# A change to a kernel

A Trainium2 kernel in Tile. Each change is traced through the code before it is run; then its result is given, and at the end why.

## The inputs

From the reference program:

~~~python
D_MODEL = 2048
BATCH = 1
SEQ = 256
DEPTH = 2
N_MIXERS = 2
N_GDN_LAYERS = (DEPTH + 1) // 2
N_DSA_LAYERS = DEPTH // 2
GDN_QK_HEADS = 16
GDN_V_HEADS = 32
GDN_DK = 128
GDN_DV = 128
GDN_CONV = 4
GDN_CHUNK = 64
GDN_QK_W = GDN_QK_HEADS * GDN_DK
GDN_V_W = GDN_V_HEADS * GDN_DV
GDN_IN_W = 2 * GDN_QK_W + 2 * GDN_V_W + 2 * GDN_V_HEADS
DSA_HEADS = 16
DSA_KV_HEADS = 4
DSA_GROUP = DSA_HEADS // DSA_KV_HEADS
DSA_DH = 128
IDX_HEADS = 16
IDX_DIM = 128
TOPK_MAX = 256
Q_BLOCK = 128
DSA_IN_W = DSA_HEADS * DSA_DH + 2 * DSA_KV_HEADS * DSA_DH + IDX_HEADS * IDX_DIM + IDX_DIM + IDX_HEADS
N_BUCKETS = 32
MAX_DISTANCE = 128
D_FF = 5120
FFN_CONV = 3
PLE_DIM = 256
DN_ALPHA = (2.0 * DEPTH) ** 0.25
DN_BETA = (8.0 * DEPTH) ** -0.25
LN_EPS = 1e-5
RMS_EPS = 1e-6
kernel_name = "hybrid_gdn_dsa_convglu_deepnorm"
~~~

The reference program's inputs, by name, type and shape:

~~~text
x: float32 [1, 256, 2048]
p: float32 [2, 1, 256, 256]
gdn_w_in: float32 [1, 2048, 12352]
gdn_conv_w: float32 [1, 4, 8192]
gdn_a_log: float32 [1, 32]
gdn_dt_bias: float32 [1, 32]
gdn_norm_g: float32 [1, 128]
gdn_w_o: float32 [1, 4096, 2048]
dsa_w_in: float32 [1, 2048, 5264]
dsa_kidx_ln_g: float32 [1, 128]
dsa_kidx_ln_b: float32 [1, 128]
dsa_w_o: float32 [1, 2048, 2048]
rel_bias: float32 [32, 16]
ln1_g: float32 [2, 2048]
ln1_b: float32 [2, 2048]
ffn_w_gate: float32 [2, 2048, 5120]
ffn_w_up: float32 [2, 2048, 5120]
ffn_conv_w: float32 [2, 3, 5120]
ffn_w_down: float32 [2, 5120, 2048]
ln2_g: float32 [2, 2048]
ln2_b: float32 [2, 2048]
ple_w_proj: float32 [2, 256, 2048]
ple_w_gate: float32 [2, 2048, 2048]
~~~

## The kernel

This version passes the check below. Parts that the changes do not touch are left out, as marked.

~~~python
import math
from contextlib import ExitStack
import numpy as np
import concourse.bass as bass
from concourse import mybir
F32 = mybir.dt.float32
F32R = mybir.dt.float32r
I32 = mybir.dt.int32
AF = mybir.ActivationFunctionType
ALU = mybir.AluOpType
PSUM = bass.MemoryType.PSUM
DRAM = bass.MemoryType.DRAM
P = 128
S = 256
D = 2048
KT = D // P
D_FF = 5120
ALPHA = 4.0 ** 0.25
LN_EPS = 1e-5
RMS_EPS = 1e-6
BIG = 3.0e38
SENT = -3.4e38
NR = 383
W_AHEAD = 1000
C_IDENT, C_TRI, C_QMIN, C_CMIN, C_CAUSAL, C_XINIT, C_ONES = 0, 128, 256, 384, 512, 640, 896
N_CONST = 1024
def constants():
# ... lines 28 to 43 left out
    b = np.where(d < 16, d, np.minimum(large, 31))
    return c, (np.arange(32)[:, None] == b[None, :]).astype(np.float32)
def bcast(ap, n, axis):
    dims = [list(x) for x in ap.ap]
    dims.insert(axis, [0, n])
    return bass.AP(tensor=ap.tensor, offset=ap.offset, ap=dims)
class Trunk:
    def __init__(self, nc, tc, ctx, t):
        self.nc, self.tc, self.t = nc, tc, t
        pool = lambda **k: ctx.enter_context(tc.tile_pool(**k))
        self.const = pool(name="const", bufs=1)
        self.hl = pool(name="hl", bufs=3)
# ... lines 56 to 58 left out
        self.wp = pool(name="wp", bufs=3, side="right")
        self.mm = pool(name="mm", bufs=4, space=PSUM)
        self.sp = pool(name="sp", bufs=2, space=PSUM)
        self.dr = pool(name="dr", bufs=2, space=DRAM)
        self.ident = self.const.tile([P, P], F32, tag="ident", name="ident")
        nc.sync.dma_start(out=self.ident, in_=t["cst"][:, C_IDENT:C_IDENT + P])
        cst = self.cst = self.cp.tile([P, N_CONST - P], F32, tag="cst", name="cst")
        self.tri = cst[:, C_TRI - P:C_TRI - P + P]
# ... lines 67 to 71 left out
        self.xT = self.xtp.tile([P, KT, 2, S], F32R, tag="xT", name="xT")
        self.behind, self.first = [], ()
    def after(self, ins, to, sync=False):
        kind = mybir.DependencyClass.Sync if sync else mybir.DependencyClass.NoSync
        self.tc.add_manual_dep(ins.ins, to.ins.name, mybir.DependencyInfo(kind, mybir.DependencyReason.DATA),
                               reason="order")
    def weights(self, src, rows, nk, *cols):
        nc = self.nc
        shape = [P, nk, sum(n for _, n in cols)]
        raw = self.wp.tile(shape, F32, tag="raw", name="raw")
        o = 0
        for c0, n in cols:
            nc.sync.dma_start(out=raw[:, :, o:o + n],
                              in_=src[rows:rows + nk * P, c0:c0 + n].rearrange("(k p) n -> p k n", p=P))
            o += n
        hi = self.hl.tile(shape, F32R, tag="hi", name="hi")
        lo = self.hl.tile(shape, F32R, tag="lo", name="lo")
        with self.tc.high_priority(offset=W_AHEAD):
            act = nc.scalar.activation(hi, raw, AF.Copy)
            ins = nc.vector.tensor_tensor(lo, raw, hi.bitcast(F32), op=ALU.subtract)
        if self.behind:
            self.after(ins, self.behind.pop())
        if self.first:
            for y, to in zip((act, ins), self.first):
                self.after(y, to)
            self.first = ()
        return hi, lo
    def gemm_t_steps(self, src, c0, n, x, done, kt=KT):
        nc = self.nc
        for c in range(c0, c0 + n, 256):
            w = min(256, c0 + n - c)
            nt = [(o, min(P, w - o)) for o in range(0, w, P)]
            ps = [self.mm.tile([P, 512], F32, tag="mm", name="mm_ps") for _ in nt]
            nk = 1024 // w
            for k0 in range(0, kt, nk):
                hi, lo = self.weights(src, k0 * P, nk, (c, w))
                for k in range(nk):
                    for (o, m), q in zip(nt, ps):
                        nc.tensor.matmul(q[:m, :], hi[:, k, o:o + m], x[:, k0 + k].rearrange("p a b -> p (a b)"),
                                         start=k0 + k == 0, stop=False)
                for k in range(nk):
                    for (o, m), q in zip(nt, ps):
                        self.tail = nc.tensor.matmul(q[:m, S:], lo[:, k, o:o + m], x[:, k0 + k, 0, :],
                                                     start=False, stop=k0 + k == kt - 1)
                if k0 + nk < kt:
                    yield
            for (o, m), q in zip(nt, ps):
                done((c - c0 + o) // P, q[:m, :])
            yield
    def gemm_steps(self, src, c0, n, x, kt, done, also=()):
        nc = self.nc
        cols = ((c0, n), *also)
        n = sum(m for _, m in cols)
        ps = [self.mm.tile([P, 512], F32, tag="mm", name="b_ps") for _ in range(2)]
        nk = min(1 << (1024 // n).bit_length() - 1, kt)
        for k0 in range(0, kt, nk):
            m = min(nk, kt - k0)
            hi, lo = self.weights(src, k0 * P, m, *cols)
            for halves in (range(2),) if k0 + m < kt else ((0,), (1,)):
                for k in range(m):
                    for a in halves:
# ... lines 133 to 135 left out
                for k in range(m):
                    for a in halves:
                        self.last = nc.tensor.matmul(ps[a][:, :n], x(k0 + k)[:, 0, a * P:(a + 1) * P], lo[:, k, :],
                                                     start=False, stop=k0 + k == kt - 1)
                if k0 + m == kt:
                    done(a, ps[a][:, :n])
            yield
    def parted(self, pool, name, n):
        a = self.big.tile([P, 32, 2, S], F32R, tag="big", name=name + "A")
        b = pool.tile([P, n - 32, 2, S], F32R, tag=name + "B", name=name + "B") if n > 32 else None
        return lambda k: a[:, k] if k < 32 else b[:, k - 32]
    @staticmethod
    def go_(*steps):
        steps = list(steps)
        while steps:
            steps = [g for g in steps if next(g, steps) is not steps]
    def gemm_t(self, *args):
        self.go_(self.gemm_t_steps(*args))
    def gemm(self, *args):
        self.go_(self.gemm_steps(*args))
    def fold(self, pool, out, ps):
        nc = self.nc
        m = ps.shape[0]
        t = pool.tile([P, S], F32, tag="fold", name="fold", bufs=2)
        nc.scalar.activation(t[:m], ps[:, S:], AF.Copy)
        nc.vector.tensor_tensor(out, ps[:, :S], t[:m], op=ALU.add)
    def split(self, hi, lo, src):
        return (self.nc.scalar.activation(hi, src, AF.Copy),
                self.nc.vector.tensor_tensor(lo, src, hi.bitcast(F32), op=ALU.subtract))
    def to_xT(self, xT, x, a, k0, to=None):
        ps = self.sp.tile([P, 4, P], F32, tag="sp", name="t_ps")
        for k in range(4):
            self.turned = self.nc.tensor.transpose(ps[:, k], x[:, k * P:(k + 1) * P], self.ident)
            if to is not None:
                self.after(self.turned, to)
        return self.split(xT[:, k0:k0 + 4, 0, a * P:(a + 1) * P], xT[:, k0:k0 + 4, 1, a * P:(a + 1) * P], ps)
    def rows(self, pool, src, n, tag, bufs=1, start=None):
        r = pool.tile([P, n], F32, tag=tag, name=tag, bufs=bufs)
        ins = self.nc.gpsimd.dma_start(out=r, in_=bass.AP(tensor=src.tensor, offset=src.offset, ap=[[0, P], [1, n]]))
        if start is not None:
            self.after(ins, start, sync=True)
        return r
    def columns(self, pool, srcs, tag):
        nc = self.nc
        n = sum(x.shape[0] for x in srcs)
        r = pool.tile([n, P], F32, tag=tag + "_r", name=tag + "_r")
# ... lines 182 to 185 left out
        ps = self.sp.tile([P, n], F32, tag="sp", name="col_ps")
        nc.tensor.transpose(ps, r, self.ident[:n, :n])
        c = pool.tile([P, n], F32, tag=tag, name=tag)
        nc.vector.tensor_copy(c, ps)
        return c
    def residual(self, xb, ps, st):
        self.nc.vector.scalar_tensor_tensor(xb, xb, ALPHA, ps, op0=ALU.mult, op1=ALU.add)
        self.nc.vector.bn_stats(st, xb)
    def moments(self, pool, st, eps):
        nc = self.nc
        mv = pool.tile([P, 2], F32, tag="mv", name="mv", bufs=4)
        nc.vector.bn_aggr(mv, st)
        nc.vector.tensor_scalar(mv[:, 1:2], mv[:, 1:2], eps, None, op0=ALU.add)
        return mv[:, 0:1], self.rsqrt(pool, mv[:, 1:2], 1)
    def rsqrt(self, pool, z, n):
        nc = self.nc
        y = pool.tile([P, n], F32, tag=f"rs{n}", name=f"rs{n}", bufs=4)
        t = pool.tile([P, n], F32, tag=f"rt{n}", name=f"rt{n}", bufs=2)
# ... lines 204 to 207 left out
        for _ in range(3):
            nc.vector.tensor_tensor(t, y, y, op=ALU.mult)
            nc.vector.tensor_tensor(t, t, z, op=ALU.mult)
            nc.vector.scalar_tensor_tensor(y, t, 1.5, y, op0=ALU.add, op1=ALU.mult)
        return y
    def layer_norm(self, pool, st, g, b, gb, copies):
        nc, x, xT = self.nc, self.x, self.xT
        with self.tc.high_priority():
            mv = pool.tile([P, 2, 2], F32, tag="lmv", name="lmv")
            z = pool.tile([P, 2], F32, tag="lz", name="lz")
# ... lines 218 to 221 left out
            nm = pool.tile([P, 1], F32, tag="lnm", name="lnm")
            nc.vector.scalar_tensor_tensor(nm, mv[:, 1, 0:1], -1.0, r[:, 1:2], op0=ALU.mult, op1=ALU.mult)
            parts = []
            for k0 in range(0, KT, 2):
                n = 2 if k0 < 4 else 0 if k0 % 4 else 4
                if n:
                    x0, x1 = (x[:, a, k0 * P:(k0 + n) * P] for a in range(2))
                    dve = nc.vector.tensor_scalar(x0, x0, mv[:, 0, 0:1], r[:, 0:1], op0=ALU.subtract, op1=ALU.mult)
                    act = nc.scalar.activation(x1, x1, AF.Identity, scale=r[:, 1:2], bias=nm)
                    if k0 >= 4:
                        self.after(act, parts[k0 // 4 - 1])
                    if not k0:
                        self.behind = [dve] * 2
                        for c in copies:
                            self.after(c, act)
                ps = self.sp.tile([P, 2, S], F32, tag="bk" if k0 % 4 else "sp", name="n_ps")
# ... lines 238 to 242 left out
                xb = pool.tile([P, 2, S], F32, tag="xb", name="xb", bufs=2)
                for k in range(2):
                    gk, bk = gb[:, k0 + k:k0 + k + 1], gb[:, KT + k0 + k:KT + k0 + k + 1]
                    ins = nc.scalar.activation(xb[:, k], ps[:, k], AF.Identity, scale=gk, bias=bk)
                parts.append(ins)
                hi, lo = (xT[:, k0:k0 + 2, j] for j in range(2))
                nc.vector.tensor_copy(hi, xb)
                nc.vector.tensor_tensor(lo, xb, hi.bitcast(F32), op=ALU.subtract)
        def affine(pool, nb, start, bufs=1):
            cs = slice(nb * 512, (nb + 1) * 512)
            gr, br = (self.rows(pool, r[cs], 512, k, bufs, start) for r, k in ((g, "lng"), (b, "lnb")))
            def apply():
                for a in range(2):
                    nc.vector.tensor_tensor(x[:, a, cs], x[:, a, cs], gr, op=ALU.mult)
                    nc.vector.tensor_tensor(x[:, a, cs], x[:, a, cs], br, op=ALU.add)
            return apply
        return affine
    def gdn_gates(self, pool, w, gk):
        nc, t = self.nc, self.t
        ab, dt, al, gr = w[:64, 0:S], w[:, 256:288], w[:, 288:320], w[:64, 320:448]
        self.gemm_t(t["gdn_w_in"], 12288, 64, self.xT, lambda n, ps: self.fold(pool, ab, ps))
        self.after(nc.scalar.activation(al, al, AF.Exp), self.halves[0])
        ps = self.sp.tile([P, 2, 64], F32, tag="sp", name="ab_ps")
        for a in range(2):
            nc.tensor.transpose(ps[:, a], ab[:, a * P:(a + 1) * P], self.ident[:64, :64])
        x, e, s, s2, q, g = (
            w[:, o:o + 64].rearrange("p (a h) -> p a h", a=2) for o in range(448, 832, 64))
        nc.vector.tensor_tensor(x, ps[:, :, 0:32], bcast(dt, 2, 1), op=ALU.add)
        nc.vector.scalar_tensor_tensor(e, x, -1.0, x, op0=ALU.mult, op1=ALU.max)
        nc.scalar.activation(e, e, AF.Exp, scale=-1.0)
        nc.vector.tensor_scalar(s, e, 2.0, None, op0=ALU.add)
        nc.vector.reciprocal(s, s)
        nc.vector.tensor_tensor(s, s, e, op=ALU.mult)
        nc.vector.tensor_tensor(s2, s, s, op=ALU.mult)
        nc.vector.tensor_scalar(q, s2, 1.0 / 17, None, op0=ALU.mult)
        for m in (15, 13, 11, 9, 7, 5, 3):
            nc.vector.scalar_tensor_tensor(q, q, 1.0 / m, s2, op0=ALU.add, op1=ALU.mult)
        nc.vector.scalar_tensor_tensor(q, q, 1.0, s, op0=ALU.add, op1=ALU.mult)
        nc.vector.tensor_scalar(x, x, 0.0, None, op0=ALU.max)
        nc.vector.scalar_tensor_tensor(x, q, 2.0, x, op0=ALU.mult, op1=ALU.add)
        nc.vector.scalar_tensor_tensor(g, x, -1.0, bcast(al, 2, 1), op0=ALU.mult, op1=ALU.mult)
        self.beta = gk.tile([P, 2, 32], F32, tag="beta", name="beta")
        nc.scalar.activation(self.beta, ps[:, :, 32:64], AF.Exp, scale=-1.0)
        nc.vector.tensor_scalar(self.beta, self.beta, 1.0, None, op0=ALU.add)
        nc.vector.reciprocal(self.beta, self.beta)
        self.gc = gk.tile([P, 2, 32], F32, tag="gc", name="gc")
        self.gout = gk.tile([P, 32], F32, tag="go", name="go")
        g64 = g.rearrange("p a h -> p (a h)")
        pc = self.sp.tile([P, 256], F32, tag="sp", name="gc_ps")
        nc.tensor.matmul(pc[:, 0:64], self.tri, g64, start=True, stop=True)
        nc.tensor.matmul(pc[:, 64:96], self.ones, g[:, 0], start=True, stop=True)
        nc.tensor.matmul(pc[:64, 128:256], g64, self.tri, start=True, stop=True)
        nc.vector.tensor_copy(self.gc.rearrange("p a h -> p (a h)"), pc[:, 0:64])
        nc.vector.tensor_tensor(self.gout, pc[:, 64:96], self.gc[:, 0], op=ALU.subtract)
        nc.vector.tensor_copy(gr, pc[:64, 128:256])
        self.grow = self.dr.tile([64, P], F32, tag="grow", name="grow", bufs=1)
        nc.gpsimd.dma_start(out=self.grow, in_=gr)
    def gdn(self, ahead):
        nc, tc, t = self.nc, self.tc, self.t
        oT = self.oT = self.big.tile([P, 32, 2, S], F32R, tag="big", name="oT")
        with tc.tile_pool(name="gk", bufs=1) as gk, tc.tile_pool(name="gw", bufs=1) as pool:
            cw = gk.tile([P, 4, 64], F32, tag="cw", name="cw")
            ng = gk.tile([P, 1], F32, tag="ng", name="ng")
            xs = [pool.tile([P, 2, 512], F32, tag=k, name="x_in") for k in ("v", "vt", "zs", "u")]
            cr = pool.tile([64, 4, P], F32, tag="ld", name="cr")
            w = pool.tile([P, 1024], F32, tag="L", name="gates")
            def load(nb, to=None):
                for a in range(2):
                    nc.sync.dma_start(out=xs[nb][:, a], in_=t["x"][a * P:(a + 1) * P, nb * 512:(nb + 1) * 512])
                for a in range(2):
                    self.halves = self.to_xT(self.xT, xs[nb][:, a], a, nb * 4, to)
                later = {0: [(w[:, 256 + 32 * i:288 + 32 * i], bass.AP(tensor=t[k].tensor, offset=t[k].offset,
                                                                       ap=[[0, P], [1, 32]]))
                             for i, k in enumerate(("gdn_dt_bias", "gdn_a_log"))],
                         1: [(cr, t["gdn_conv_w"].rearrange("k (n c) -> n k c", c=P)), (self.cst, t["cst"][:, P:]),
                             (ng, t["gdn_norm_g"].rearrange("(p o) -> p o", o=1))]}.get(nb, ())
                for out, src in later:
                    self.after(nc.gpsimd.dma_start(out=out, in_=src), self.turned, sync=True)
            def taps(to):
                nc.gpsimd.tensor_scalar(ng, ng, 0.5, None, op0=ALU.mult)
                ps = self.sp.tile([P, 4, 64], F32, tag="sp", name="cw_ps")
                for k in range(4):
                    self.after(nc.tensor.transpose(ps[:, k], cr[:, k], self.ident[:64, :64]), to)
                nc.vector.tensor_copy(cw, ps)
            self.gdn_groups(pool, gk, cw, ng, oT, load, taps, lambda: self.gdn_gates(pool, w, gk), ahead)
    def gdn_groups(self, pool, gk, cw, ng, oT, load, taps, gates, ahead):
        nc, t = self.nc, self.t
        w_in = t["gdn_w_in"]
        pm = pool.tile([P, 8, P], F32, tag="pm", name="pm")
        nc.gpsimd.memset(pm, 0.0)
        W = pool.tile([P, 2, 4, P], F32, tag="W", name="W")
        nc.gpsimd.memset(W, 0.0)
        pads = [pool.tile([P, 3 + S], F32, tag=f"pd{i}", name=f"pd{i}") for i in range(2)]
        for pd in pads:
            nc.gpsimd.memset(pd[:, 0:3], 0.0)
        h4 = range(4)
        five = lambda ap: ap.rearrange("p (j r) t -> p j r t", r=2)
        def conv(n0, out):
            def done(n, ps):
                pd = pads[n % 2]
                self.fold(pool, pd[:, 3:], ps)
                ac = pool.tile([P, S], F32, tag="ac", name="ac", bufs=2)
                w = cw[:, :, n0 + n]
                nc.scalar.activation(ac, pd[:, 3:], AF.Identity, scale=w[:, 3:4])
                for k in (2, 1, 0):
                    nc.vector.scalar_tensor_tensor(ac, pd[:, k:k + S], w[:, k:k + 1], ac, op0=ALU.mult, op1=ALU.add)
                o = out(n)
                nc.scalar.activation(o, ac, AF.Tanh, scale=0.5)
                nc.vector.scalar_tensor_tensor(o, o, 1.0, ac, op0=ALU.add, op1=ALU.mult)
            return done
        def decays(s):
            g = s["g"]
            dm = s["qd"] = pool.tile([P, 2, 4, P], F32, tag="qd", name="qd", bufs=2)
            nc.sync.dma_start(out=dm, in_=bass.AP(tensor=self.grow.tensor, offset=self.grow.offset + 4 * g * P,
                                                    ap=[[0, P], [32 * P, 2], [1, 4 * P]]))
            do = s["qo"] = pool.tile([P, 4, P], F32, tag="qo", name="qo", bufs=2)
            L = s["L"] = pool.tile([P, 2, 4, P], F32, tag="L", name="L")
            for h in h4:
                nc.scalar.activation(do[:, h], dm[:, 1, h], AF.Exp, bias=self.gout[:, 4 * g + h:4 * g + h + 1])
            for a in range(2):
                for h in h4:
                    gc = self.gc[:, a, 4 * g + h:4 * g + h + 1]
                    nc.vector.tensor_scalar(L[:, a, h], dm[:, a, h], gc, 0.0, op0=ALU.subtract, op1=ALU.max)
                    nc.vector.scalar_tensor_tensor(dm[:, a, h], dm[:, a, h], gc, self.qmin, op0=ALU.subtract, op1=ALU.min)
                nc.scalar.activation(L[:, a], L[:, a], AF.Exp, scale=-1.0)
                nc.scalar.activation(dm[:, a], dm[:, a], AF.Exp)
        def keys(g, rest=()):
            s = {"g": g}
            q = s["q"] = pool.tile([P, 2, S], F32, tag="q", name="q")
            k = s["k"] = pool.tile([P, 2, S], F32, tag="k", name="k")
            steps = (self.gemm_t_steps(w_in, 2048 + 256 * g, 256, self.xT, conv(16 + 2 * g, lambda n: k[:, n])),
                     self.gemm_t_steps(w_in, 256 * g, 256, self.xT, conv(2 * g, lambda n: q[:, n])))
            if not g:
                for nb in range(4):
                    load(nb, self.tail if nb else None)
                    if nb:
                        next(steps[1])
                    if nb == 3:
                        taps(self.tail)
                    self.first = self.halves
                    next(steps[0])
                next(steps[1])
                gates()
            for x in steps:
                for _ in x:
                    if rest:
                        rest.pop(0)()
            return s
        def sums(s):
            g = s["g"]
            pss = self.sp.tile([P, 8], F32, tag="sp", name="ss_ps")
            for i, y in enumerate((s["k"], s["q"])):
                sq = pool.tile([P, 2, S], F32, tag="y0", name="sq")
                nc.scalar.activation(sq, y, AF.Square)
                for h in range(2):
                    for a in range(2):
                        nc.tensor.matmul(pss[:, 4 * i + 2 * h + a:][:, 0:1], sq[:, h, a * P:(a + 1) * P],
                                         self.ones[:, 0:1], start=True, stop=True)
            small = lambda tag, *shape: pool.tile([P, *shape], F32, tag=tag, name=tag, bufs=2)
# ... lines 402 to 407 left out
            nc.vector.tensor_scalar(wq.rearrange("p h a -> p (h a)"), ss[:, 4:8], RMS_EPS * 128.0, None, op0=ALU.mult)
            jar = lambda ap: bcast(ap.rearrange("p (j a) -> p a j", a=2), 2, 3)
            beta = self.beta[:, :, 4 * g:4 * g + 4].rearrange("p a (j r) -> p a j r", r=2)
            nc.vector.tensor_tensor(c, beta, jar(ik), op=ALU.mult)
# ... lines 412 to 414 left out
        def blocks(s):
            g, q, k, c, dm, L = (s[x] for x in ("g", "q", "k", "c", "qd", "L"))
            def gram(y):
                p1 = self.sp.tile([P, 2, S], F32, tag="sp", name="g1_ps")
                p2 = self.sp.tile([P, 2, P], F32, tag="sp", name="g2_ps")
                for j in range(2):
                    nc.tensor.matmul(p1[:, j], k[:, j, 0:P], y[:, j], start=True, stop=True)
                    nc.tensor.matmul(p2[:, j], k[:, j, P:S], y[:, j, P:S], start=True, stop=True)
                return p1, p2
            p1, p2 = gram(k)
            for a, ps in enumerate((p1, p2)):
                for h in h4:
                    nc.vector.scalar_tensor_tensor(L[:, a, h], ps[:, h // 2, 0:P], c[:, a, h // 2, h % 2:h % 2 + 1],
                                                   L[:, a, h], op0=ALU.mult, op1=ALU.mult)
            lt = self.dr.tile([8, 4, 32, 32], F32, tag="lt", name="lt")
            for b in range(4):
                nc.sync.dma_start(out=lt[:, b].rearrange("q i j -> i q j"),
                                    in_=L[32 * b:32 * b + 32, :, :, 32 * b:32 * b + 32].rearrange("p a h j -> p (a h) j"))
            ld = s["ld"] = pool.tile([P, 32, 32], F32, tag="ld", name="ld")
            nc.sync.dma_start(out=ld, in_=bass.AP(tensor=lt.tensor, offset=lt.offset, ap=[[0, 4], [1024, 32], [1, 1024]]))
            n21 = s["n21"] = pool.tile([P, 4, P], F32, tag="n21", name="n21", bufs=2)
            nc.vector.tensor_tensor(five(n21), bcast(p1[:, :, P:S], 2, 2), five(s["qo"]), op=ALU.mult)
            p1, p2 = gram(q)
            for a, ps in enumerate((p1, p2)):
                nc.vector.tensor_tensor(five(dm[:, a]), bcast(ps[:, :, 0:P], 2, 2), five(dm[:, a]), op=ALU.mult)
            nc.vector.tensor_tensor(five(s["qo"]), bcast(p1[:, :, P:S], 2, 2), five(s["qo"]), op=ALU.mult)
        def substitute(s):
            ld = s["ld"]
            xi = pool.tile([P, 8, 32], F32, tag="xi", name="xi", bufs=2)
            tmp = pool.tile([P, 8, 32], F32, tag="xt", name="xt", bufs=2)
            nc.gpsimd.tensor_copy(xi, self.xinit.rearrange("p (c j) -> p c j", c=8))
            for i in range(31):
                w, m = 31 - i, i // 4 + 1
                nc.gpsimd.tensor_tensor(tmp[:, :m, :w], bcast(ld[:, i + 1:, i], m, 1),
                                        xi[:, :m, i:i + 1].to_broadcast([P, m, w]), op=ALU.mult)
                nc.gpsimd.tensor_tensor(xi[:, :m, i + 1:], xi[:, :m, i + 1:], tmp[:, :m, :w], op=ALU.subtract)
            tt = s["tt"] = self.dr.tile([8, 4, 8, 4, 32], F32, tag="tt", name="tt")
            for e in range(4):
                nc.gpsimd.dma_start(out=tt[:, :, :, e].rearrange("q b c j -> (q b) c j"), in_=xi[32 * e:32 * e + 32])
        def mul(lhs, rhs, ps=None, start=None):
            ps = ps if ps is not None else self.sp.tile([P, 4, P], F32, tag="bk", name="s_ps")
            for h in h4:
                ins = nc.tensor.matmul(ps[:, h], lhs[:, h], rhs[:, h], start=True, stop=True)
                if start is not None and not h:
                    self.after(ins, start, sync=True)
            return ps
        def inverses(s):
            for b in range(4):
                nc.gpsimd.dma_start(out=pm[32 * b:32 * b + 32, :, 32 * b:32 * b + 32],
                                    in_=s["tt"][:, b].rearrange("q c e j -> (c e) q j"))
            for a in range(2):
                ps = self.sp.tile([P, 4, 96], F32, tag="bk", name="w_ps")
                mul(s["L"][:, a], pm[:, 4 * a:4 * a + 4, 32:], ps)
                for b in (1, 2, 3):
                    nc.scalar.activation(W[:32 * b, a, :, 32 * b:32 * b + 32], ps[:32 * b, :, 32 * b - 32:32 * b], AF.Copy)
        def values(s):
            g, sv = s["g"], s["sv"]
            v = pool.tile([P, 4, S], F32, tag="v", name="v")
            self.gemm_t(w_in, 4096 + 512 * g, 512, self.xT, conv(32 + 4 * g, lambda n: v[:, n]))
            vt = s["vt"] = pool.tile([P, 2, 4, P], F32, tag="vt", name="vt")
            def turn(a):
                ps = self.sp.tile([P, 4, P], F32, tag="sp", name="v_ps")
                for h in h4:
                    nc.tensor.transpose(ps[:, h], v[:, h, a * P:(a + 1) * P], self.ident)
                for h in h4:
                    nc.scalar.activation(vt[:, a, h], ps[:, h], AF.Identity, scale=sv[:, a, h // 2, h % 2:h % 2 + 1])
            return [lambda: turn(0), lambda: turn(1)]
        def zgate(s, rest):
            zs = s["zs"] = pool.tile([P, 2, 512], F32, tag="zs", name="zs")
            def done(a, ps):
                nc.scalar.activation(zs[:, a], ps, AF.Tanh, scale=0.5)
                nc.vector.scalar_tensor_tensor(zs[:, a], zs[:, a], 1.0, ps, op0=ALU.add, op1=ALU.mult)
            for j, _ in enumerate(self.gemm_steps(w_in, 8192 + 512 * s["g"], 512, lambda k: self.xT[:, k], KT, done)):
                if j > 2 and rest:
                    rest.pop(0)()
        def solve(s):
            vt = s["vt"]
            u = s["u"] = pool.tile([P, 2, 4, P], F32, tag="u", name="u")
            for a in range(2):
                rhs = vt[:, a]
                if a:
                    ps = mul(s["n21"], u[:, 0])
                    for h in h4:
                        ins = nc.vector.scalar_tensor_tensor(rhs[:, h], ps[:, h], s["nc1"][:, h:h + 1], rhs[:, h],
                                                             op0=ALU.mult, op1=ALU.add)
                y0 = pool.tile([P, 4, P], F32, tag="y0", name="y0")
                nc.scalar.activation(y0, mul(pm[:, 4 * a:4 * a + 4], rhs, start=ins if a else None), AF.Copy)
                y = y0
                for i in range(3):
                    ps = mul(W[:, a], y)
                    y = u[:, a] if i == 2 else pool.tile([P, 4, P], F32, tag="y", name="y", bufs=2)
                    nc.vector.tensor_tensor(y, y0, ps, op=ALU.subtract)
        def outputs(s):
            g, u = s["g"], s["u"]
            ss = pool.tile([P, 2, 2, 2], F32, tag="oss", name="oss", bufs=2)
            f = pool.tile([P, 2, 2, 2], F32, tag="of", name="of", bufs=2)
            parts = []
            for a in range(2):
                ps = self.sp.tile([P, 4, P], F32, tag="bk", name="o_ps")
                for h in h4:
                    if a:
                        nc.tensor.matmul(ps[:, h], s["qo"][:, h], u[:, 0, h], start=True, stop=False)
                    nc.tensor.matmul(ps[:, h], s["qd"][:, a, h], u[:, a, h], start=not a, stop=True)
                sq = pool.tile([P, P], F32, tag="sqs", name="sqs")
                for h in h4:
                    nc.scalar.activation(sq, ps[:, h], AF.Square, accum_out=ss[:, a, h // 2, h % 2:h % 2 + 1])
                nc.vector.scalar_tensor_tensor(f[:, a], ss[:, a], 1.0 / 128, bcast(s["wq"][:, :, a], 2, 2),
# ... lines 522 to 524 left out
            def gate(a):
                ot = pool.tile([P, 4, P], F32, tag="y", name="ot", bufs=2)
                for h in h4:
                    ins = nc.vector.scalar_tensor_tensor(ot[:, h], parts[a][:, h], fa[:, 4 * a + h:4 * a + h + 1],
                                                         s["zs"][:, a, h * P:(h + 1) * P], op0=ALU.mult, op1=ALU.mult)
                def turn():
                    ps = self.sp.tile([P, 4, P], F32, tag="bk", name="ot_ps")
                    for h in h4:
                        t = nc.tensor.transpose(ps[:, h], ot[:, h], self.ident)
                        if not h:
                            self.after(t, ins, sync=True)
                    hi = oT[:, 4 * g:4 * g + 4, 0, a * P:(a + 1) * P]
                    lo = oT[:, 4 * g:4 * g + 4, 1, a * P:(a + 1) * P]
                    nc.scalar.activation(hi, ps, AF.Identity, scale=ng)
                    nc.vector.scalar_tensor_tensor(lo, ps, ng, hi.bitcast(F32), op0=ALU.mult, op1=ALU.subtract)
                return turn
            return [gate(a) for a in range(2)]
        def front(s):
            decays(s)
            sums(s)
            blocks(s)
# ... lines 546 to 548 left out
        for g in range(8):
            s = n
            rest += values(s)
            if g:
                zgate(s, rest)
                rest = []
            else:
                zgate(s, [])
            if g < 7:
                n = keys(g + 1, rest)
            else:
                ahead()
            inverses(s)
            if g < 7:
# ... lines 563 to 568 left out
    BLOCKS = ((0, 512), (512, 512), (1024, 512), (1536, 512))
    def project_steps(self, src, h, kt, i):
        c, n = self.BLOCKS[i]
        done = lambda a, ps: self.residual(self.x[:, a, c:c + n], ps, self.st[:, a, i])
        return self.gemm_steps(src, c, n, h, kt, done)
    def project(self, pool, src, h, kt, g, b, prepare, side=1, begun=None):
        blocks = self.BLOCKS
        st = self.st = pool.tile([P, 2, len(blocks), 6], F32, tag="st", name="st")
        steps = lambda i: self.project_steps(src, h, kt, i)
        self.go_(*(begun or [steps(i) for i in range(side)]))
        gb = self.columns(pool, [r.rearrange("(k p) -> k p", p=P) for r in (g, b)], "gb")
        fill = prepare()
        for i in range(side, len(blocks) - 1):
            self.go_(steps(i))
        last = steps(len(blocks) - 1)
        for _ in range(kt // 2 - 1):
            next(last)
        with self.tc.high_priority():
            self.go_(last)
        return self.layer_norm(pool, st, g, b, gb, fill()[-2:])
    def ffn(self, i, affine):
        nc, tc, t = self.nc, self.tc, self.t
        with tc.tile_pool(name="hp", bufs=1) as hp, tc.tile_pool(name="fp", bufs=1) as pool:
            NF = D_FF // P
            hT = self.parted(hp, "hT", NF)
            cw = self.fcw
            gates = {}
            pads = [pool.tile([P, 2 + S], F32, tag=f"fpd{i}", name=f"fpd{i}") for i in range(2)]
            for pd in pads:
                nc.gpsimd.memset(pd[:, 0:2], 0.0)
            def gate(n, ps):
                pd = pads[n % 2]
                self.fold(pool, pd[:, 2:], ps)
                ac = gates[n] = pool.tile([P, S], F32, tag="fac", name="fac", bufs=3)
                nc.scalar.activation(ac, pd[:, 2:], AF.Identity, scale=cw[:, 2, n:n + 1])
                for k in (1, 0):
                    nc.vector.scalar_tensor_tensor(ac, pd[:, k:k + S], cw[:, k, n:n + 1], ac,
                                                   op0=ALU.mult, op1=ALU.add)
                self.mark = nc.scalar.activation(ac, ac, AF.Silu)
            def up(n, ps):
                h = pool.tile([P, S], F32, tag="fh", name="fh", bufs=2)
                self.fold(pool, h, ps)
                nc.vector.tensor_tensor(h, h, gates[n], op=ALU.mult)
                self.split(hT(n)[:, 0], hT(n)[:, 1], h)
            distances = self.distances(pool) if not i else iter(())
            for n in range(0, NF, 2):
                steps = (self.gemm_t_steps(t["ffn_w_gate"][i], n * P, 256, self.xT, lambda m, ps: gate(n + m, ps)),
                         self.gemm_t_steps(t["ffn_w_up"][i], n * P, 256, self.xT, lambda m, ps: up(n + m, ps)))
                if n:
                    for x in steps:
                        self.go_(x)
                else:
                    self.go_(*steps)
                if n % 4 == 0:
                    next(distances, None)
                if n in (6, 14, 22, 30):
                    affine(pool, n // 8, self.mark)()
            return self.project(pool, t["ffn_w_down"][i], hT, NF, t["ln2_g"][i], t["ln2_b"][i], lambda: self.fill)
    def prepare(self, i, pool):
        nc, t = self.nc, self.t
        cw = self.columns(pool, [t["ffn_conv_w"][i, k].rearrange("(n c) -> n c", c=P) for k in range(3)], "fcw")
        self.fcw = cw.rearrange("p (k n) -> p k n", k=3)
        pw = self.pw = pool.tile([P, 2, D], F32, tag="pw", name="pw")
        pt = pw[:, 0, D - 512:].rearrange("p (a d) -> p a d", a=2)
        nc.gpsimd.dma_start(out=pt, in_=t["p"][i, 0].rearrange("(a q) d -> q a d", q=P))
        pT = pool.tile([P, 2, 2, S], F32R, tag="pT", name="pT")
        ps = self.sp.tile([P, 2, 2, P], F32, tag="sp", name="p_ps")
# ... lines 636 to 640 left out
        def fill():
            ins = []
            for _ in range(2):
                nb = left.pop(0)
                self.gemm(t["ple_w_proj"][i], nb * 512, 512, lambda k: pT[:, k], 2, lambda a, ps: ins.append(
                    nc.scalar.activation(pw[:, a, nb * 512:(nb + 1) * 512], ps, AF.Copy)))
            return ins
        self.fill = fill
        return fill
    def ple(self, i, affine, xT=None, out=None):
        nc, tc, t, x = self.nc, self.tc, self.t, self.x
        rest = []
        def turn():
            if rest:
                rest.pop(0)()
        with tc.tile_pool(name="pp", bufs=1) as pool:
            def done(nb):
                cs = slice(nb * 512, (nb + 1) * 512)
                def f(a, ps):
                    s = pool.tile([P, 512], F32, tag="sg", name="sg", bufs=2)
                    nc.scalar.activation(s, ps, AF.Sigmoid)
                    nc.vector.tensor_tensor(s, s, self.pw[:, a, cs], op=ALU.mult)
                    nc.vector.tensor_tensor(x[:, a, cs], x[:, a, cs], s, op=ALU.add)
                    if out is not None:
                        nc.sync.dma_start(out=out[0, a * P:(a + 1) * P, cs], in_=x[:, a, cs])
                    if xT is not None:
                        rest.append(lambda: self.to_xT(xT, x[:, a, cs], a, nb * 4))
                return f
            steps = [self.gemm_steps(t["ple_w_gate"][i], nb * 512, 512, lambda k: self.xT[:, k], KT, done(nb))
                     for nb in range(4)]
            loaded = []
            for j in range(6):
                for g in steps[:2]:
                    next(g)
                if j < 4:
                    loaded.append(affine(pool, j, self.last, 4))
                if j >= 2:
                    loaded.pop(0)()
            self.go_(steps[0])
            self.go_(steps[1])
            for g in steps[2:]:
                for j, _ in enumerate(g):
                    if 0 < j < 7:
                        turn()
        return turn
    def distances(self, pool):
        nc, t = self.nc, self.t
        rb = pool.tile([32, 16], F32, tag="rb", name="rb")
        nc.gpsimd.dma_start(out=rb, in_=t["rel_bias"])
        oh = pool.tile([32, NR], F32, tag="xb", name="oh", bufs=2)
        nc.gpsimd.dma_start(out=oh, in_=t["onehot"])
        yield
        ps = self.sp.tile([16, NR], F32, tag="sp", name="f_ps")
        nc.tensor.matmul(ps, rb, oh, start=True, stop=True)
        fs = pool.tile([16, NR], F32, tag="xb", name="fs", bufs=2)
        nc.vector.tensor_copy(fs, ps)
        fd = self.dr.tile([16, NR], F32, tag="fd", name="fd", bufs=1)
        nc.gpsimd.dma_start(out=fd, in_=fs)
        R = 16 * NR
        fx = self.fx = self.dr.tile([P, R + 1], F32, tag="fx", name="fx", bufs=1)
        for o in range(0, R, R // 8):
            yield
            ins = nc.gpsimd.dma_start(out=fx[:, o:o + R // 8], in_=bass.AP(tensor=fd.tensor, offset=fd.offset + o,
                                                                           ap=[[0, P], [1, R // 8]]))
            self.after(ins, self.mark, sync=True)
    def dsa(self, pool, xT, oT, rest):
        nc, tc, t = self.nc, self.tc, self.t
# ... lines 708 to 710 left out
        wi = pool.tile([P, 2, 16], F32, tag="wi", name="wi")
        kiT = pool.tile([P, S], F32, tag="kiT", name="kiT")
        ki = pool.tile([P, 2, P + 16], F32, tag="ki", name="ki")
        v = pool.tile([P, 2, 512], F32, tag="vv", name="vv")
        NI, NV = P + 16, 184
        def keys_values(a, ps):
            nc.scalar.activation(ki[:, a], ps[:, :NI], AF.Copy)
            nc.scalar.activation(v[:, a, :NV], ps[:, NI:], AF.Copy)
        def keys():
            mv = pool.tile([P, 2, 2], F32, tag="kmv", name="kmv")
            z = pool.tile([P, 2], F32, tag="kz", name="kz")
            for a in range(2):
                st = pool.tile([P, 6], F32, tag="kst", name="kst", bufs=2)
# ... lines 724 to 732 left out
        def turn():
            pt = self.sp.tile([P, 2, P], F32, tag="sp", name="ki_ps")
            for a in range(2):
                nc.tensor.transpose(pt[:, a], ki[:, a, :P], self.ident)
            nc.vector.tensor_copy(kiT, pt.rearrange("p a s -> p (a s)"))
        sc = [pool.tile([P, span[a]], F32, tag=f"sc{a}", name=f"sc{a}") for a in range(2)]
        first = []
        def index(h, ps):
            qi = pool.tile([P, S], F32, tag="qi", name="qi", bufs=2)
            self.fold(pool, qi, ps)
            if h > 1:
                score(h, qi)
            else:
                first.append(qi)
        def score(h, qi):
            p2 = self.sp.tile([P, 3 * P], F32, tag="sp", name="sc_ps")
            parts = (p2[:, 0:P], p2[:, P:])
            for a in range(2):
                nc.tensor.matmul(parts[a], qi[:, a * P:(a + 1) * P], kiT[:, :span[a]], start=True, stop=True)
            rl = pool.tile([P, 3 * P], F32, tag="rl", name="rl", bufs=2)
            self.mark = nc.scalar.activation(rl, p2, AF.Relu)
            for a, r in enumerate((rl[:, 0:P], rl[:, P:])):
                if h:
                    nc.vector.scalar_tensor_tensor(sc[a], r, wi[:, a, h:h + 1], sc[a], op0=ALU.mult, op1=ALU.add)
                else:
                    nc.vector.tensor_scalar(sc[a], r, wi[:, a, 0:1], None, op0=ALU.mult)
        steps = (self.gemm_steps(w_in, 5120, NI, lambda k: xT[:, k], KT, keys_values, ((2560, NV),)),
                 self.gemm_t_steps(w_in, 3072, 256, xT, index))
        next(steps[1])
        for _ in range(2):
# ... lines 763 to 766 left out
        bias = [pool.tile([P, 16, span[a]], F32, tag=f"bias{a}", name=f"bias{a}") for a in range(2)]
        def scores(n, ps):
            index(n + 2, ps)
            if n < 8:
                a, h = n // 4, n % 4 * 4
                ins = nc.gpsimd.dma_start(out=bias[a][:, h:h + 4],
                                          in_=bass.AP(tensor=fx.tensor, offset=fx.offset + 255 - P * a + NR * h,
                                                      ap=[[R, P], [NR, 4], [1, span[a]]]))
                self.after(ins, self.mark, sync=True)
# ... lines 776 to 778 left out
        for _ in range(6):
# ... lines 780 to 785 left out
        for a in range(2):
            dg = sc[a][:, span[a] - P:]
            nc.vector.tensor_tensor(dg, dg, self.cmin, op=ALU.min)
            for i in range(8):
                m8 = pool.tile([P, 8], F32, tag="m8", name="m8", bufs=2)
# ... lines 791 to 797 left out
        kT = pool.tile([P, 4, S], F32, tag="kT", name="kT")
        self.gemm_t(w_in, 2048, 512, xT, lambda n, ps: self.fold(pool, kT[:, n], ps))
        def attend(h, ps):
            j = h // 4
            q = pool.tile([P, S], F32, tag="qq", name="qq", bufs=2)
            self.fold(pool, q, ps)
            lg = self.sp.tile([P, 3 * P], F32, tag="sp", name="lg_ps")
            pr = pool.tile([P, 3 * P], F32, tag="pr", name="pr", bufs=2)
            sl = (slice(0, P), slice(P, 3 * P))
            sm = pool.tile([P, 4], F32, tag="sm", name="sm", bufs=2)
# ... lines 808 to 817 left out
            tp = self.sp.tile([P, 3, P], F32, tag="bk", name="tp_ps")
            for m in range(3):
                nc.tensor.transpose(tp[:, m], pr[:, m * P:(m + 1) * P], self.ident)
            pT = pool.tile([P, 3, P], F32, tag="prT", name="prT", bufs=2)
            nc.scalar.activation(pT, tp, AF.Copy)
            po = self.sp.tile([P, S], F32, tag="bk", name="po_ps")
# ... lines 824 to 829 left out
    def run(self, out):
        nc, tc, t = self.nc, self.tc, self.t
        begun = [self.project_steps(t["gdn_w_o"], lambda k: self.oT[:, k], 32, i) for i in range(2)]
        def ahead():
            for _ in range(4):
                for g in begun:
                    next(g)
        self.gdn(ahead)
        xp = tc.alloc_tile_pool(name="xp", bufs=1, side="right")
        x = self.x = xp.tile([P, 2, D], F32, tag="x", name="x")
        nc.sync.dma_start(out=x, in_=t["x"].rearrange("(a q) d -> q a d", q=P))
        pp = tc.alloc_tile_pool(name="pw0", bufs=1, side="right")
        with tc.tile_pool(name="l1", bufs=1) as pool:
# ... lines 843 to 845 left out
        big = self.big.tile([P, 32, 2, S], F32R, tag="big", name="xT2")
        xT, aT = big[:, :16], big[:, 16:]
        rest = self.ple(0, affine, xT=xT)
        pp.release()
        with tc.tile_pool(name="da", bufs=1) as pool:
            self.dsa(pool, xT, aT, rest)
        pp = tc.alloc_tile_pool(name="pw1", bufs=1, side="right")
        with tc.tile_pool(name="l1", bufs=1) as pool:
# ... lines 854 to 859 left out
_SQUEEZE = ("x", "gdn_w_in", "gdn_conv_w", "gdn_a_log", "gdn_dt_bias", "gdn_norm_g", "gdn_w_o",
            "dsa_w_in", "dsa_kidx_ln_g", "dsa_kidx_ln_b", "dsa_w_o")
_KEEP = ("p", "rel_bias", "ln1_g", "ln1_b", "ln2_g", "ln2_b", "ffn_w_gate", "ffn_w_up", "ffn_conv_w",
         "ffn_w_down", "ple_w_proj", "ple_w_gate")
def kernel(**inputs):
# ... lines 865 to 874 left out
    for n, a in host.items():
        arrays[f"in_{n}"] = a
        t[n] = nc.dram_tensor(f"in_{n}", a.shape, mybir.dt.from_np(a.dtype), kind="ExternalInput").ap()
    out = nc.dram_tensor("out_0", (1, S, D), F32, kind="ExternalOutput").ap()
# ... lines 879 to 883 left out
~~~

## The check

Each version is built for the chip and then run in the instruction-level simulator with its race detector on. The run must end, and the outputs must be finite and agree with the reference within bounds. A version can fail by a data race, a semaphore race, a deadlock, NaN or inf, wrong values, a read of memory that it has not written, or a refusal by the build. The simulator fills memory that was never written with NaN and refuses most reads of bytes that still belong to an earlier tile. Tile gives a tile its slot at its first write; tiles of one tag take their slots in the order in which the code first writes them, while other ready work may be reordered; a deadlock over slots is found when the kernel is built. The race detector takes semaphore waits and drains, with what follows from them, as order. Queue order serves between TensorE's matmuls and transposes, except in the row-tile case below; on another engine it does not order a compute instruction's write after an earlier compute instruction's read, whatever the distance. It also counts as data races, when nothing orders them, two engines on one PSUM bank and 32-partition quadrant, reads included; two matmuls from different row tiles of one tiling mode into one bank and quadrant; and two Pool instructions in which different Q7 cores both read or both write the same 16 partitions, the cores being counted from each operand's start partition. A wait on an engine's compute instruction covers its earlier compute instructions. Most reads of SBUF or PSUM bytes last written under another tensor's name are refused, padding included.

## Change 1, to the kernel above

~~~diff
--- before.py
+++ after.py
@@ -96,13 +96,13 @@
                 self.after(y, to)
             self.first = ()
         return hi, lo
-    def gemm_t_steps(self, src, c0, n, x, done, kt=KT):
+    def gemm_t_steps(self, src, c0, n, x, done, kt=KT, most=KT, bank=None):
         nc = self.nc
         for c in range(c0, c0 + n, 256):
             w = min(256, c0 + n - c)
             nt = [(o, min(P, w - o)) for o in range(0, w, P)]
-            ps = [self.mm.tile([P, 512], F32, tag="mm", name="mm_ps") for _ in nt]
-            nk = 1024 // w
+            ps = [bank if bank is not None else self.mm.tile([P, 512], F32, tag="mm", name="mm_ps") for _ in nt]
+            nk = min(1024 // w, most)
             for k0 in range(0, kt, nk):
                 hi, lo = self.weights(src, k0 * P, nk, (c, w))
                 for k in range(nk):
@@ -257,10 +257,14 @@
                     nc.vector.tensor_tensor(x[:, a, cs], x[:, a, cs], br, op=ALU.add)
             return apply
         return affine
-    def gdn_gates(self, pool, w, gk):
+    def gates_steps(self, pool, w):
+        return self.gemm_t_steps(self.t["gdn_w_in"], 12288, 64, self.xT,
+                                 lambda n, ps: self.fold(pool, w[:64, 0:S], ps), most=4,
+                                 bank=self.sp.tile([P, 512], F32, tag="bk", name="gt_ps"))
+    def gdn_gates(self, pool, w, gk, steps):
         nc, t = self.nc, self.t
         ab, dt, al, gr = w[:64, 0:S], w[:, 256:288], w[:, 288:320], w[:64, 320:448]
-        self.gemm_t(t["gdn_w_in"], 12288, 64, self.xT, lambda n, ps: self.fold(pool, ab, ps))
+        self.go_(steps)
         self.after(nc.scalar.activation(al, al, AF.Exp), self.halves[0])
         ps = self.sp.tile([P, 2, 64], F32, tag="sp", name="ab_ps")
         for a in range(2):
@@ -324,8 +328,9 @@
                 for k in range(4):
                     self.after(nc.tensor.transpose(ps[:, k], cr[:, k], self.ident[:64, :64]), to)
                 nc.vector.tensor_copy(cw, ps)
-            self.gdn_groups(pool, gk, cw, ng, oT, load, taps, lambda: self.gdn_gates(pool, w, gk), ahead)
-    def gdn_groups(self, pool, gk, cw, ng, oT, load, taps, gates, ahead):
+            self.gdn_groups(pool, gk, cw, ng, oT, load, taps, self.gates_steps(pool, w),
+                            lambda steps: self.gdn_gates(pool, w, gk, steps), ahead)
+    def gdn_groups(self, pool, gk, cw, ng, oT, load, taps, gsteps, gates, ahead):
         nc, t = self.nc, self.t
         w_in = t["gdn_w_in"]
         pm = pool.tile([P, 8, P], F32, tag="pm", name="pm")
@@ -381,8 +386,9 @@
                         taps(self.tail)
                     self.first = self.halves
                     next(steps[0])
-                next(steps[1])
-                gates()
+                    if nb < 3:
+                        next(gsteps)
+                gates(gsteps)
             for x in steps:
                 for _ in x:
                     if rest:
@@ -431,7 +437,9 @@
                 nc.sync.dma_start(out=lt[:, b].rearrange("q i j -> i q j"),
                                     in_=L[32 * b:32 * b + 32, :, :, 32 * b:32 * b + 32].rearrange("p a h j -> p (a h) j"))
             ld = s["ld"] = pool.tile([P, 32, 32], F32, tag="ld", name="ld")
-            nc.sync.dma_start(out=ld, in_=bass.AP(tensor=lt.tensor, offset=lt.offset, ap=[[0, 4], [1024, 32], [1, 1024]]))
+            for e in h4:
+                nc.sync.dma_start(out=ld[32 * e:32 * e + 32], in_=bass.AP(tensor=lt.tensor, offset=lt.offset,
+                                                                          ap=[[1024, 32], [1, 1024]]))
             n21 = s["n21"] = pool.tile([P, 4, P], F32, tag="n21", name="n21", bufs=2)
             nc.vector.tensor_tensor(five(n21), bcast(p1[:, :, P:S], 2, 2), five(s["qo"]), op=ALU.mult)
             p1, p2 = gram(q)
~~~

### Trace

1. Hunks in order.
- `gemm_t_steps` gains `most` and `bank`; `nk = min(1024 // w, most)`; `ps` may be a given PSUM tile.
- New `gates_steps`: 64 columns from 12288, `most=4`, tile `gt_ps` [128, 512] F32 in pool `sp` (bufs=2), tag "bk"; `gdn_gates` drains `steps`.
- `gdn` builds the generator and passes it as `gsteps`.
- `keys(0)`: `next(gsteps)` after `next(steps[0])` for nb < 3; `next(steps[1])` after the loop is removed; `gates(gsteps)`.
- `blocks`: one broadcast DMA into `ld` becomes four, 32 partitions each.

2. Existing callers. With `most=KT=16`, w=256 gives min(4, 16) = 4, and w=64 would give 16. `bank=None` keeps tag "mm". Nothing changes for them.

3. Gates generator by hand. w = 64, `nt = [(0, 64)]`, nk = 4, k0 = 0, 4, 8, 12. Weight tiles are [128, 4, 64], 1 KiB per partition, under tags raw/hi/lo sized for 4 KiB. The `hi` matmuls write `q[:64, :]`, 512 fp32, one bank; `start` only at k = 0. The `lo` matmuls add into `q[:64, S:]`, `stop` at k = 15. Yields follow k0 = 0, 4, 8; k0 = 12 runs on into `done`. Three `next(gsteps)` consume the first three, `go_(steps)` the fourth plus `fold` into `w[:64, 0:S]`, which is `ab`.

4. Is xT written before each gates trip reads it? Trip nb reads `x[:, 4nb..4nb+3]`, both halves. `load(nb)` runs `to_xT(..., nb * 4, to)` for a = 0, 1 at the top of the same iteration. nb=0 reads k 0..3 after load(0); nb=2 reads 8..11 after load(2); the last trip reads 12..15 after load(3). Every read follows its writer.

5. Accumulation. `gt_ps` is live from nb=0 to the fold. The Trainium skill, "PSUM — Partial Sum Buffer", states that a `first_mm` matmul clears the written bits of its whole bank on the quadrants it writes. `gt_ps` fills a full bank as its own live tile, so the interleaved `start=True` matmuls of steps[0] and steps[1] land in other banks and leave its bits alone.

6. PSUM count. mm 4 banks; sp has tags "sp" and "bk", 2 each; total 8. "bk" already exists with 2 KiB tiles (`s_ps` [128, 4, 128]). `gt_ps` is 2 KiB: no growth.

7. Slot order on "bk". `gt_ps` is created first and first written at nb=0. Other "bk" writers (`mul`, `inverses`, `outputs`, `n_ps`, `attend`) come after `keys(0)`. During the loop `to_xT` and `taps` use "sp". mm holds steps[0] (2 banks) and steps[1] (2 banks), all four, and the gates no longer need one. No tile waits on `gt_ps`.

8. The removed `next(steps[1])`. steps[1] advances at nb = 1, 2, 3: k0 = 0, 4, 8. Formerly the extra call did k0 = 12 and `conv`, freeing mm banks for the gates. steps[0] advances four times; at nb=3 it does k0 = 12 and `done`, which reads `cw`, written by `taps` just before. After `gates`, `for x in steps` finishes steps[0] with no work, then steps[1] runs k0 = 12 and `conv(2 * g)` into `q`. With g=0 `rest` is `()`, so no pop. `q` is complete before `keys` returns and `sums` reads it. Its mm banks stay held through `gdn_gates`, which besides `gt_ps` uses only "sp" tiles (`ab_ps`, `gc_ps`). `ab_ps` is last read by the beta Exp and `gc_ps` takes the other slot; two slots suffice.

9. Manual edges via `self.tail`. The gates trip now sets `self.tail`, so `load(nb, self.tail)` orders the transposes of nb behind the last gates matmul of nb−1, which depends only on load(nb−1) and its own weights. At nb=3, `taps(self.tail)` follows steps[1]'s tail, as before. All edges point backwards in program order on TensorE; no cycle forms from them.

10. `self.first`. It is set to `self.halves`, consumed by the `weights` call of `next(steps[0])` and reset to `()`, so the gates' `weights` adds no edge. `self.behind` is empty here. The Exp edge to `self.halves[0]` still names load(3)'s activation, on ScalarE and earlier.

11. Weight slots, bufs=3. First-write order of raw/hi/lo: s0k0, g0, s1k0, s0k4, g4, s1k4, s0k8, g8, s1k8, s0k12, g12, s1k12. Released in that order, tile n in effect waits for tile n−3's readers. s0k4's hi needs s0k0's matmuls, which need load(0) only. g4 needs g0. s1k4 needs s1k0. s0k8's split is edged behind load(2)'s halves, whose transposes follow g4's matmuls, needing g4's hi, which needs g0 released: backward again. High priority on the splits could place g8's activation early on ScalarE; it waits on g4's matmuls, needing load(1)'s split, and the scheduler issues it only once its slot is free. On the sync queue, raw loads wait on earlier splits for their slots. No deadlock appears.

12. Neighbours on PSUM. The fold reads `ps[:, S:]` on ScalarE, then `ps[:, :S]` on VectorE with `t[:m]`, which depends on the ScalarE copy; both wait on the matmuls into the tile. One PSUM input only. All gates matmuls have K = 128, so no row tiles differ. The 64-partition output interleaved with 128-wide matmuls targets a different bank.

13. The `w` tile under tag "L": the fold is still written at the same program point; `dt`, `al` come from the gpsimd DMAs of load(0). `w` is released after the `grow` DMA, before `decays` writes `L`.

14. The `ld` DMAs. Old source: `[[0, 4], [1024, 32], [1, 1024]]`, partition 32e + r gets row r. New: for each e, partitions 32e..32e+31 get rows 0..31 of 1024 floats. `lt` holds 8·4·32·32 = 32·1024 elements; the last read index is 31·1024 + 1023 = 32767, in bounds. Destination [32, 32, 32] is 1024 contiguous floats per partition, matching the 2-dim source as the old 3-dim form matched. `h4` is `range(4)`. The destinations are disjoint.

15. Ordering of these DMAs. The Trainium skill, "DMA: Bandwidth & Descriptors", states that the same queue does not order a DMA reading what an earlier one wrote. Each new source AP carries `tensor=lt.tensor`, so Tile records the read against the four `lt[:, b]` writes and waits on each. `substitute` reads `ld[:, i + 1:, i]` over all 128 partitions, overlapping all four writes, so it waits on all four. Tag "ld" has one slot: the first write of each new `ld` waits for release of the previous tile (`cr`, then the earlier `ld`); the three later DMAs write the same tile, allocated only after that release. How `substitute` is placed in the loop is in lines left out and unchanged.

16. Weighing. No fault was found. The values equal the old ones up to the order of hi/lo accumulation. The riskiest new access is the long-open accumulation in `gt_ps` across other groups' starts, closed by `bank=self.sp.tile([P, 512], F32, tag="bk", name="gt_ps")`, a private full bank; next are the later `ld` DMAs, ordered by the slot release. The forecast is a pass.

Verdict before the run: it passes the check (chance of passing: 85 in 100).

### Result

The version passed the check. It also gave the right result on a Trainium2 chip.

## Why change 1 passed

A near version deadlocked:

~~~text
DeadlockException: Deadlock detected!
Tile mm_ps_187 (needed by I-195, InstMatmult from kernel.py::110) is waiting for a slot of tag 'mm' of pool 'mm' (bufs=4); all of that tag's slots are held by mm_ps_128, mm_ps_129, mm_ps_152, mm_ps_186.
Tile xi_2349 (needed by I-2351, InstTensorCopy from kernel.py::452) is waiting for a slot of tag 'xi' (without tag= or offset=, a tile's tag is its name) of pool 'gw' (bufs=2); all of that tag's slots are held by xi_1413, xi_607.
[cut]
~~~

From that version to this one:

~~~diff
--- before.py
+++ after.py
@@ -97,10 +97,10 @@
             self.first = ()
         return hi, lo
-    def gemm_t_steps(self, src, c0, n, x, done, kt=KT, most=KT):
+    def gemm_t_steps(self, src, c0, n, x, done, kt=KT, most=KT, bank=None):
         nc = self.nc
         for c in range(c0, c0 + n, 256):
             w = min(256, c0 + n - c)
             nt = [(o, min(P, w - o)) for o in range(0, w, P)]
-            ps = [self.mm.tile([P, 512], F32, tag="mm", name="mm_ps") for _ in nt]
+            ps = [bank if bank is not None else self.mm.tile([P, 512], F32, tag="mm", name="mm_ps") for _ in nt]
             nk = min(1024 // w, most)
             for k0 in range(0, kt, nk):
@@ -260,5 +260,6 @@
     def gates_steps(self, pool, w):
         return self.gemm_t_steps(self.t["gdn_w_in"], 12288, 64, self.xT,
-                                 lambda n, ps: self.fold(pool, w[:64, 0:S], ps), most=4)
+                                 lambda n, ps: self.fold(pool, w[:64, 0:S], ps), most=4,
+                                 bank=self.sp.tile([P, 512], F32, tag="bk", name="gt_ps"))
     def gdn_gates(self, pool, w, gk, steps):
         nc, t = self.nc, self.t
~~~

The change keeps the gates' accumulation open from nb=0 to the fold, beside `steps[0]` and `steps[1]`. Each of those has w=256, two entries in `nt`, two "mm" tiles: 2 + 2 = 4, all of `bufs=4`. The rule comes from the message: a tile waits for a slot of its tag until a holder is released.

In the near version the gates tile also took tag "mm". The order of first writes is steps[0] (2 tiles), gates (1), steps[1] (2), five in all. The message matches: `mm_ps_128, mm_ps_129, mm_ps_152, mm_ps_186` hold the slots and `mm_ps_187` waits; likely 152 is the gates tile and 186/187 are steps[1]'s pair. The earliest release is steps[0]'s `done` at nb=3, and it needs steps[0]'s weights for k0 = 12. By the code, the `hi` and `lo` tiles of steps[1] for k0 = 0, 4 and 8 are written before those and are read by matmuls into the waiting tile, so they keep all three slots of their tags in `hl` (`bufs=3`); the printed part of the message does not show this link. `taps` does not hold the release back, since `fold` reads `ps` without `cw`. The `xi` wait is likely downstream. A deadlock found at build gives no program.

`bank=self.sp.tile([P, 512], F32, tag="bk", name="gt_ps")` moves the tile to "bk", which nothing else printed in `keys(0)` writes. The original kernel had no shortage because `gates()` ran after the loop, both "mm" pairs then being finished. The private full bank also keeps other `start=True` matmuls off its written bits, as the Trainium skill, "PSUM — Partial Sum Buffer", requires.

The trace in hindsight. Steps 6 and 7 decided it: "mm" is full with 2 + 2 tiles, and `gt_ps` lives under "bk", 4 + 2 + 2 = 8 banks. The near run confirms that this was the live risk. Step 16 credited the right line but ranked the written bits as the main danger; the danger a run shows is slot exhaustion, and a shared bank was not run. Step 7's "come after `keys(0)`" and step 15's placement of `substitute` rested on left-out lines; step 11's scheduling claim and step 14's acceptance of the 2-dim source were guesses about the builder. The passing build settles these, and the chip run settles the values.

To carry over. When a change interleaves one more PSUM accumulation with generators already in progress, count the tiles of each tag that are open at once against the pool's `bufs`, and check that the earliest release does not sit behind an instruction that needs the missing slot.
